# One block of long convolution, mLSTM, adaptive attention and PEER experts

A Trainium2 kernel in raw Bass, and a series of changes to it. Each change is traced through the code, then its result is given.

Each compute engine has a `Queue` with one semaphore: `mark` adds one increment to an instruction, `after` waits for a count, and `enter`, `before`, `here` and `leave` turn step numbers into counts inside a `nc.Fori` loop. Weight tiles are fetched by `nc.sync` into four `ring` slots, gated by `half_used`. In most layers `split` rounds a tile to `w_hi` on ScalarE and takes the remainder `w_lo` on VectorE, and TensorE sums three products in a PSUM bank. The expert layer fills the 128 rows of `acts` in two `activate` calls, the first with whole tiles beside the top-16 search and the second with split tiles. A loop of 16 trips then builds selection rows in `hot1` and `hot2`, multiplies them on TensorE and gates `acts`, after which `add_experts` runs in memory that `five.close()` has released.

## The inputs

The reference program's inputs, by name, type and shape:

~~~text
x: float32 [1, 256, 1024]
norm_mix_pre: float32 [1024]
norm_mix_post: float32 [1024]
norm_mlp_pre: float32 [1024]
norm_mlp_post: float32 [1024]
w_in: float32 [1024, 3600]
b_gates: float32 [16]
conv_w: float32 [3, 2560]
conv_b: float32 [2560]
mlstm_norm_w: float32 [512]
hyena_norm_w: float32 [512]
filt_w1: float32 [33, 64]
filt_b1: float32 [64]
filt_w2: float32 [64, 64]
filt_b2: float32 [64]
filt_w3: float32 [64, 64]
filt_b3: float32 [64]
filt_w4: float32 [64, 2048]
filt_freq: float32 [3, 64]
filt_bias: float32 [2, 512]
w_out: float32 [1024, 1024]
w_mlp_in: float32 [1024, 4096]
w_mlp_out: float32 [4096, 1024]
c_2: float32 [1, 1024]
w_ada_2: float32 [1, 1024, 6144]
b_ada_2: float32 [1, 6144]
norm1_g_2: float32 [1, 1024]
w_in_2: float32 [1, 1024, 2048]
pool_w_2: float32 [1, 4, 128, 128]
pool_scale_2: float32 [1, 512]
w_out_2: float32 [1, 1024, 1024]
norm2_g_2: float32 [1, 1024]
peer_wq_2: float32 [1, 1024, 2048]
peer_subkeys_2: float32 [1, 2, 128, 128]
peer_u_2: float32 [1, 16384, 1024]
peer_v_2: float32 [1, 16384, 1024]
final_g_2: float32 [1024]
~~~

## The kernel

This version passes the check below. Parts that the changes do not touch are left out, as marked.

~~~python
import math
from contextlib import ExitStack
import numpy as np
import concourse.bass as bass
import concourse.mybir as mybir
P = 128
T = 256
TT = T // P
D = 1024
DC = D // P
FF = 4 * D
HALF = 512
HC = HALF // P
M_HEADS = 4
FILTER_EMB, FILTER_HIDDEN = 33, 64
A_HEADS, A_DIM = 8, 64
HEAD_ORDER = (0, 2, 4, 6, 1, 3, 5, 7)
BRANCHES = ((128, 1), (512, 4), (2048, 16))
WINDOWS = (2, 4, 8, 16)
PAD = 16
PEER_HEADS, NKEYS, TOPK = 8, 128, 16
SLOTS = PEER_HEADS * TOPK
GROUPS = 8
N_MOD = 6
EPS = 1e-6
NEG = -1e30
LOWEST = -3.0e38
BESIDE = 28
GROUP = 4
RING = 4
TILE = D
F32 = mybir.dt.float32
F32R = mybir.dt.float32r
U32 = mybir.dt.uint32
ALU = mybir.AluOpType
ACT = mybir.ActivationFunctionType
AX = mybir.AxisListType
STREAM = {}
# ... lines 39 to 43 left out
N_TILES = _at
COLS = {}
# ... lines 46 to 52 left out
N_COLS = _at
CONST = {}
# ... lines 55 to 58 left out
N_CONST = _at
# ... lines 60 to 68 left out
COUNT_AT = A_HEADS * P + A_HEADS * T
ATT_COLS = COUNT_AT + HC * T
class Queue:
    def __init__(self, engine, sem):
        self.engine, self.sem, self.n, self.i, self.per = engine, sem, 32, None, 0
        engine.sem_inc(sem, self.n)
    def after(self, *steps):
        for sem, value in steps:
            self.engine.wait_ge(sem, value)
    def mark(self, instruction):
        instruction.then_inc(self.sem, 1)
        self.n += 1
        return (self.sem, self.n if self.i is None else self.n + self.i * self.per)
    def enter(self, i, per):
        self.i, self.per, self.first = i, per, self.n
    def again(self, i):
        self.i, self.n = i, self.first
    def leave(self, trips):
        assert self.n == self.first + self.per, (self.n - self.first, self.per)
        self.n = self.first + trips * self.per
        self.i = None
        return (self.sem, self.n)
    def before(self, nth):
        assert self.first + nth > self.per
        return (self.sem, self.i * self.per + (self.first + nth - self.per))
    def last(self):
        return (self.sem, self.n)
    def here(self, nth):
        return (self.sem, self.i * self.per + (self.first + nth))
    def last_at(self, back=0):
        return (self.sem, self.i * self.per + (self.n + back))
def build(nc, x_d, tiles_d, u_d, v_d, ada_d, cols_d, const_d, const1_d, att_d, gate_w_d, f1_d, f23_d, f4_d,
          fbias_d, poolw_d, keys_d, out_d):
    ctx = ExitStack()
    with ctx:
        def sem(name):
            return ctx.enter_context(nc.semaphore(name))
        def sb(name, shape, stack=ctx, dt=F32):
            return stack.enter_context(nc.sbuf_tensor(name, [P, *shape], dt))
        PE = Queue(nc.tensor, sem("pe_steps"))
        VE = Queue(nc.vector, sem("vector_steps"))
        SE = Queue(nc.scalar, sem("scalar_steps"))
        GP = Queue(nc.gpsimd, sem("gpsimd_steps"))
        banks = [ctx.enter_context(nc.psum_tensor(f"bank{n}", [P, 512], F32)) for n in range(8)]
        freed = {}
        def free(*numbers):
            PE.after(*(freed[b] for b in numbers if b in freed))
# ... lines 116 to 128 left out
        def col(name, c=0, n=1, rows=P):
            return cols[0:rows, COLS[name] + c:COLS[name] + c + n]
        def col_at(name, c):
            return cols[:, bass.ds(c + COLS[name], 1)]
        def cst(name, n, rows=P):
            return const[0:rows, CONST[name]:CONST[name] + n]
        ident, ones = cst("ident", P), cst("ones", P)
        iota = cst("iota", P)
        eps_col = cst("eps", 1)
        def load(engine, name, out, in_):
            s = sem("loaded_" + name)
            engine.dma_start(out, in_).then_inc(s, 16)
            return (s, 16)
        tables = [0]
        def load_table(function):
            n = tables[0]
            tables[0] += 1
            SE.mark(nc.scalar.activation(table_out[:, n:n + 1], eps_col, function))
# ... lines 147 to 149 left out
        def fetch(k, j, source):
            nc.sync.wait_ge(half_used, 2 * j + 2)
            nc.sync.dma_start(ring[:, k, :], source.rearrange("a p n -> p (a n)")).then_inc(tile_loaded[k], 16)
        def arrived(k, j):
            return (tile_loaded[k], (j - k) * (16 // RING) + 16)
        def used(j, half=1):
            return (half_used, j * 2 + (half + 1 + 2 * RING))
        half_rounded, half_split = sem("half_rounded"), sem("half_split")
        whole = [0]
        def split(k, j, beside=None):
            nc.scalar.wait_ge(*arrived(k, j))
            rest = None
            if beside is not None:
                nc.scalar.wait_ge(*used(j - 2))
                rest = beside()
            for half in range(2):
                at = slice(half * HALF, (half + 1) * HALF)
                nc.scalar.wait_ge(*used(j - 2, half))
                nc.scalar.copy(w_hi[:, k % 2, at], ring[:, k, at]).then_inc(half_rounded, 1)
                nc.vector.wait_ge(half_rounded, (j - whole[0]) * 2 + (half + 1))
                if half == 0 and rest is not None:
                    rest()
                nc.vector.tensor_tensor(w_lo[:, k % 2, at], ring[:, k, at], w_hi[:, k % 2, at],
                                        ALU.subtract).then_inc(half_split, 1)
        def parts_of(j, half):
            return (half_split, (j - whole[0]) * 2 + (half + 1))
        def add_parts(out, weight, moving, start, stop):
            nc.tensor.matmul(out, weight[0], moving[0], start=start, stop=False)
            nc.tensor.matmul(out, weight[0], moving[1], start=False, stop=False)
            return nc.tensor.matmul(out, weight[1], moving[0], start=False, stop=stop)
        def product3(out, k, j, rhs, first=True, last=True, inputs=None):
            for half in range(2):
                PE.after(parts_of(j, half), *(inputs[half:half + 1] if inputs else ()))
                for c in range(half * DC // 2, (half + 1) * DC // 2):
                    at = slice(c * P, (c + 1) * P)
                    mm = add_parts(out, (w_hi[:, k % 2, at], w_lo[:, k % 2, at]), rhs(c), first and c == 0,
                                   last and c == DC - 1)
                mm.then_inc(half_used, 1)
        def block(k, c):
            return ring[:, k, c * P:(c + 1) * P]
        def product(out, k, j, rhs, first=True, last=True):
            PE.after(arrived(k, j))
            for c in range(DC):
                mm = nc.tensor.matmul(out, block(k, c), rhs(c), start=first and c == 0, stop=last and c == DC - 1)
                if c % (DC // 2) == DC // 2 - 1:
                    mm.then_inc(half_used, 1)
        def h_parts(c):
            return h_hi[:, c, :], h_lo[:, c, :]
        def into_parts(src, at, ready):
            SE.after(*ready)
            s = SE.mark(nc.scalar.copy(h_hi[:, at:at + 2, :], src))
            VE.after(s)
            return VE.mark(nc.vector.tensor_tensor(h_lo[:, at:at + 2, :], src, h_hi[:, at:at + 2, :],
                                                   ALU.subtract))
        def linear(name, n, evict, queues, beside=None, last=False, inputs=None):
            trips = n // RING
            base = STREAM[name]
# ... lines 207 to 235 left out
        class Evict:
            def __init__(self, dst, squares):
                self.dst, self.squares, self.steps = dst, squares, 2 if squares else 1
                self.frees = [(SE, self.steps * (k + 1)) for k in range(RING)]
            def __call__(self, k, chunk, psum, done):
                SE.after(done)
                SE.mark(nc.scalar.copy(self.dst[:, bass.ds(chunk, 1), :], psum.unsqueeze(1)))
                if self.squares:
                    add_square(k, psum)
        def copied_layer(name, n, dst, squares=False, last=False, inputs=None):
            evict = Evict(dst, squares)
            queues = [(SE, evict.steps * RING)] + ([(GP, RING)] if squares else [])
            return linear(name, n, evict, queues, last=last, inputs=inputs)
        def values(name, v_sb, scale=None):
            base = STREAM[name]
            for k in range(RING):
# ... lines 252 to 264 left out
                    yield None
            SE.after(used(base + RING - 1))
            for t in range(TT):
                factor = 1.0 if scale is None else scale[:, t:t + 1]
                freed[t] = SE.mark(nc.scalar.activation(v_sb[:, t, :], banks[t][:, :], ACT.Copy, scale=factor))
            yield freed[t]
        def inverse_root(summed, bank, width=D):
            SE.after(summed)
            root = freed[bank] = SE.mark(nc.scalar.activation(rstd[:, :], banks[bank][:, 0:T], ACT.Sqrt,
                                                              bias=eps_col, scale=1.0 / width))
            VE.after(root)
            return VE.mark(nc.vector.reciprocal(rstd[:, :], rstd[:, :]))
        def inverse_rms(bank, ready):
            PE.after(ready)
            free(bank)
            return inverse_root(PE.mark(nc.tensor.matmul(banks[bank][:, 0:T], ones, sumsq[:, :], start=True,
                                                         stop=True)), bank)
        def add_square(k, chunk):
            SE.after(GP.before(k + 1))
            s = SE.mark(nc.scalar.activation(square[:, k, :], chunk, ACT.Square))
            GP.after(s, GP.last_at() if k else GP.before(GP.per))
            GP.mark(nc.gpsimd.tensor_tensor(sumsq[:, :], sumsq[:, :], square[:, k, :], ALU.add))
        def clear_sumsq():
            GP.after(GP.mark(nc.gpsimd.memset(sumsq[:, :], 0.0)))
        def chunk_square(src, c, bank, ready, square=square):
            SE.after(ready)
            if c >= RING:
                SE.after(squared[c - RING])
            else:
                squared.clear() if c == 0 else None
                free(bank)
            PE.after(SE.mark(nc.scalar.activation(square[:, c % RING, :], src[:, c, :], ACT.Square)))
            squared.append(PE.mark(nc.tensor.matmul(banks[bank][:, 0:T], ones, square[:, c % RING, :],
                                                    start=c == 0, stop=c == DC - 1)))
            return squared[-1]
        squared = []
        def part_chunk(src, c, gain, ready, shift=None):
            SE.after(ready)
            rounded = SE.mark(nc.scalar.activation(h_hi[:, c, :], src[:, c, :], ACT.Identity,
                                                   scale=1.0 if gain is None else gain,
                                                   bias=0.0 if shift is None else shift))
            VE.after(rounded)
            if shift is None:
                rest = nc.vector.scalar_tensor_tensor(h_lo[:, c, :], src[:, c, :], gain, h_hi[:, c, :], ALU.mult,
                                                      ALU.subtract)
            else:
                rest = nc.vector.scalar_tensor_tensor(h_lo[:, c, :], src[:, c, :], shift, h_hi[:, c, :], ALU.add,
                                                      ALU.subtract)
            return VE.mark(rest)
        def residual_chunk(y, c, gain):
            GP.after(VE.mark(nc.vector.scalar_tensor_tensor(y[:, c, :], y[:, c, :], gain, rstd[:, :], ALU.mult,
                                                            ALU.mult)))
            return GP.mark(nc.gpsimd.tensor_tensor(xT[:, c, :], xT[:, c, :], y[:, c, :], ALU.add))
        def adaptive_parts(tmp, normed, shift):
            VE.after(normed)
            steps = []
            for c in range(DC):
                s = VE.mark(nc.vector.scalar_tensor_tensor(tmp[:, c, :], xT[:, c, :], gain[:, c:c + 1], rstd[:, :],
                                                           ALU.mult, ALU.mult))
                if c:
                    steps.append(part_chunk(tmp, c - 1, None, products, modulation(shift, c - 1)))
                products = s
            steps.append(part_chunk(tmp, DC - 1, None, products, modulation(shift, DC - 1)))
            return [steps[DC // 2 - 1], steps[DC - 1]]
        def modulation(n, c):
            return mod[:, n * DC + c:n * DC + c + 1]
        def adaptive_gain(name, scale):
            return VE.mark(nc.vector.scalar_tensor_tensor(gain[:, :], mod[:, scale * DC:(scale + 1) * DC], 1.0,
                                                          col(name, 0, DC), ALU.add, ALU.mult))
        loaded_x = load(nc.sync, "x", xT[:, :, :], x_d)
        loaded_const = load(nc.scalar, "const", const[:, :], const_d)
        loaded_cols = load(nc.scalar, "cols", cols[:, :], cols_d)
# ... lines 337 to 340 left out
        with ExitStack() as one:
# ... lines 342 to 362 left out
            def c1v(name, n, rows=P):
                return c1[0:rows, CONST1[name]:CONST1[name] + n]
# ... lines 365 to 388 left out
            def filter_layer(n, lhsT, rhs, ready):
                H = FILTER_HIDDEN
# ... lines 391 to 423 left out
            scaled = square
            def taps(k, at, ready):
                dst, z = cv_room[:, bass.ds(at, 1), :], scaled[:, k:k + 1, :]
                SE.after(ready)
# ... lines 428 to 438 left out
                def __call__(self, k, chunk, psum, done):
                    VE.after(done, VE.before(3 * k + 6) if k < RING - 1 else VE.here(3))
                    VE.mark(nc.vector.tensor_tensor(scaled[:, k, :], psum, rstd[:, :], ALU.mult))
                    taps((k - 1) % RING, chunk, VE.here(3 * k - 2) if k else VE.before(3 * RING - 2))
# ... lines 443 to 469 left out
            rows = {n: sb(n, [2, T], one) for n in ("lf", "row_a", "csum", "cgate", "peak", "negm")}
            def row(name):
                return rows[name][0:M_HEADS, :, :]
            PE.after(gates_ready)
# ... lines 474 to 484 left out
            def bank_row(b):
                return banks[b][0:M_HEADS, :].rearrange("p (d t) -> p d t", d=2)
# ... lines 487 to 498 left out
            def along(name, d):
                return rows[name][0:M_HEADS, 0, :] if d == 0 else rows[name][0:M_HEADS, 1, ::-1]
# ... lines 501 to 529 left out
            for order in range(2):
                for d, dst in ((0, kf), (1, kb)):
                    for t in range(TT):
# ... lines 533 to 538 left out
                        s = freed[b] = VE.mark(nc.vector.tensor_tensor(dst[:, order, t, :], banks[b][:, :],
                                                                       window[:, t, :], ALU.mult))
            nc.gpsimd.wait_ge(*s)
            nc.gpsimd.dma_start(kb[0:1, :, 0, :], fbias_d).then_inc(fbias_s, 16)
            zx = scratch[:, :, :].rearrange("p (a b c) n -> p a b (c n)", a=2, b=TT)
            for n in range(2):
# ... lines 545 to 553 left out
            zx_ready = s
            def forward(z, ready):
                PE.after(ready)
                free(0, 1, 2, 3)
                done = []
                for f in range(TT):
                    at = slice(f * P, (f + 1) * P)
                    for b, mat in ((2 * f, fwd_cos), (2 * f + 1, fwd_sin)):
                        for t in range(TT):
                            mm = nc.tensor.matmul(banks[b][:, :], mat[:, t, at], z[:, t, :], start=t == 0,
                                                  stop=t == TT - 1)
                    done.append(PE.mark(mm))
                return done
            transformed = forward(zx[:, 0, :, :], zx_ready)
            VE.after((fbias_s, 16))
            s1 = VE.mark(nc.vector.tensor_tensor(ks[:, :, :, :], kf[:, :, :, :], kb[:, :, :, :], ALU.add))
            s2 = VE.mark(nc.vector.tensor_tensor(kf[:, :, :, :], kf[:, :, :, :], kb[:, :, :, :], ALU.subtract))
            PE.after(s2)
            spec_r = [sb(f"spec_r{o}", [TT, HALF], one) for o in range(2)]
            spec_i = [sb(f"spec_i{o}", [TT, HALF], one) for o in range(2)]
            spec_n = [sb(f"spec_n{o}", [HALF], one) for o in range(2)]
            spectra = {}
            def spectrum(dst, matrix, src, b):
                free(b)
                for t in range(TT):
                    mm = nc.tensor.matmul(banks[b][:, :], matrix(t), src(t), start=t == 0, stop=t == TT - 1)
                mm = PE.mark(mm)
                SE.after(mm)
                freed[b] = SE.mark(nc.scalar.copy(dst, banks[b][:, :]))
                return freed[b]
            def filter_spectra(o):
                for f in range(TT):
                    at = slice(f * P, (f + 1) * P)
                    spectrum(spec_r[o][:, f, :], lambda t: fwd_cos[:, t, at], lambda t: ks[:, o, t, :], 4)
                    m = (lambda t: fwd_sin_a[:, t, :]) if f == 0 else (lambda t: fwd_sin[:, t, at])
                    spectrum(spec_i[o][:, f, :], m, lambda t: kf[:, o, t, :], 5)
                spectra[o] = spectrum(spec_n[o][:, :], lambda t: fwd_cos_a[:, t, :], lambda t: ks[:, o, t, :], 6)
# ... lines 591 to 593 left out
            def multiply_spectra(order, done):
                VE.after(spectra[order])
                for f in range(TT):
                    re, im = banks[2 * f][:, :], banks[2 * f + 1][:, :]
                    k_r, k_i = spec_r[order][:, f, :], spec_i[order][:, f, :]
                    k_n = spec_n[order][:, :] if f == 0 else k_r
                    VE.after(done[f])
                    VE.mark(nc.vector.tensor_tensor(yr[:, f, :], re, k_r, ALU.mult))
                    s1 = VE.mark(nc.vector.tensor_tensor(prod[:, f, :], im, k_i, ALU.mult))
                    VE.mark(nc.vector.tensor_tensor(yi[:, f, :], re, k_i, ALU.mult))
                    VE.after(s1)
                    s2 = VE.mark(nc.vector.tensor_tensor(yr[:, f, :], yr[:, f, :], prod[:, f, :], ALU.subtract))
                    freed[2 * f] = s2
                    VE.after(s2)
                    s3 = freed[2 * f + 1] = VE.mark(nc.vector.tensor_tensor(prod[:, f, :], im, k_n, ALU.mult))
                    VE.after(s3)
                    s4 = VE.mark(nc.vector.tensor_tensor(yi[:, f, :], yi[:, f, :], prod[:, f, :], ALU.add))
                return s4
            filter_spectra(0)
            s4 = multiply_spectra(0, transformed)
            filter_spectra(1)
            k_tok = sb("wts", [TT, 2 * T], one)
            guard = sb("guard", [2 * T], one)
            parts = sb("parts", [2 * T], one)
            hm = mixT[:, 0:HC, :]
            def mlstm_head(h):
                scores, peaks, negms, gate = banks[4], banks[5], banks[6], banks[7]
                den = peaks
                PE.after(qk_ready, rows_ready)
                free(4, 5, 6, 7)
                for t in range(TT):
                    mm = nc.tensor.matmul(scores[:, t * T:(t + 1) * T], cv[:, 16 + h, t * P:(t + 1) * P],
                                          cv[:, 12 + h, :], start=True, stop=True)
                sel = c1v("head_rows", M_HEADS * P, M_HEADS)[:, h * P:(h + 1) * P]
                nc.tensor.matmul(peaks[:, :], sel, rows["peak"][0:M_HEADS, :, :], start=True, stop=True)
                mm = PE.mark(nc.tensor.matmul(negms[:, :], sel, rows["negm"][0:M_HEADS, :, :], start=True,
                                              stop=True))
                split((h + 1) % RING, STREAM["ogate"] + h + 1)
                product3(gate[:, 0:T], h, STREAM["ogate"] + h, h_parts)
                VE.after(mm, ccol_ready)
                SE.after(mm)
                for t in range(TT):
                    s = freed[5] = VE.mark(nc.vector.tensor_tensor(k_tok[:, t, :], peaks[:, :], dir_mask[:, t, :],
                                                                   ALU.add))
                    SE.after(s)
                    for d in range(2):
                        at = (d * TT + t) * M_HEADS + h
                        e = SE.mark(nc.scalar.activation(k_tok[:, t, d * T:(d + 1) * T],
                                                         k_tok[:, t, d * T:(d + 1) * T], ACT.Exp,
                                                         bias=ccol[:, at:at + 1]))
                    VE.after(e)
                    s = VE.mark(nc.vector.scalar_tensor_tensor(
                        k_tok[:, t, :].rearrange("p (d n) -> p d n", d=2),
                        scores[:, t * T:(t + 1) * T].unsqueeze(1).to_broadcast([P, 2, T]), float(P) ** -0.5,
                        k_tok[:, t, :].rearrange("p (d n) -> p d n", d=2), ALU.mult, ALU.mult))
                g = freed[6] = SE.mark(nc.scalar.activation(guard[:, :], negms[:, :], ACT.Exp))
                VE.after(used(STREAM["ogate"] + h))
                freed[7] = VE.mark(nc.vector.tensor_tensor(og[:, h, :], gate[:, 0:T], rstd[:, :], ALU.mult))
                PE.after(s)
                for t in range(TT):
                    mm = nc.tensor.matmul(den[:, :], ones, k_tok[:, t, :], start=t == 0, stop=t == TT - 1)
                summed = PE.mark(mm)
                for t in range(TT):
                    mm = nc.tensor.matmul(scores[:, :], v_sb[:, t, h * P:(h + 1) * P], k_tok[:, t, :],
                                          start=t == 0, stop=t == TT - 1)
                nums = PE.mark(mm)
                VE.after(summed, g)
                s = VE.mark(nc.vector.scalar_tensor_tensor(parts[:, :], den[:, :], -1.0, guard[:, :], ALU.mult,
                                                           ALU.max))
                VE.after(s)
                s = VE.mark(nc.vector.tensor_tensor(parts[:, :], den[:, :], parts[:, :], ALU.max))
                VE.after(s)
                freed[5] = s
# ... lines 667 to 692 left out
            group_root = {"head": rows["lf"][:, 0, :], "group": rows["row_a"][:, 0, :]}
            def add_group_squares(name, bank, src, c, sq, ready):
                SE.after(ready)
                PE.after(SE.mark(nc.scalar.activation(sq[:, c, :], src[:, c, :], ACT.Square)))
# ... lines 697 to 699 left out
                return PE.mark(nc.tensor.matmul(banks[bank][0:GROUPS, 0:T], sums, sq[:, c, :], start=c == 0,
                                                stop=c == HC - 1))
            def inverse_roots(name, bank, summed, n):
                SE.after(summed)
                root = group_root[name][0:GROUPS, :]
                freed[bank] = SE.mark(nc.scalar.activation(root, banks[bank][0:GROUPS, 0:T], ACT.Sqrt,
                                                           bias=eps_col[0:GROUPS, :], scale=1.0 / n))
                VE.after(freed[bank])
                return VE.mark(nc.vector.reciprocal(root, root))
            def group_normalise(name, src, dst_at, room, gain_name, ready):
                PE.after(ready)
                free(room, room + 1)
# ... lines 712 to 766 left out
        with ExitStack() as two:
# ... lines 768 to 770 left out
            NQ = N_MOD * D // (2 * RING)
# ... lines 772 to 781 left out
            def added(half, b):
                return VE.before(b + 1 if half else 2 * b + 2)
            def ada_load(half, i, b):
                q = RING * half + b
                for step in (begun, added(half, b)):
                    nc.sync.wait_ge(*step)
                nc.sync.dma_start(ada_w[b][:, :], ada_d[bass.ds(i, 1), :, q * NQ:(q + 1) * NQ]
                                  .rearrange("a p n -> p (a n)")).then_inc(ada_loaded[b], 16)
            def ada_add(half, i, b):
                VE.after(added(half, b))
                q = RING * half + b
                VE.after((ada_loaded[b], i * 16 + 16 + half * DC * 16))
                dst = acc[:, q * NQ:(q + 1) * NQ]
                VE.mark(nc.vector.scalar_tensor_tensor(dst, ada_w[b][:, :], sc[:, bass.ds(i, 1)], dst,
                                                       ALU.mult, ALU.add))
# ... lines 797 to 859 left out
        with ExitStack() as three:
# ... lines 861 to 891 left out
            def scores(t, first_bank):
                S = (t + 1) * P
# ... lines 894 to 910 left out
                return s
            def exponentials(t, ready):
                p, st = probs[t], stats[t]
                VE.after(ready)
                VE.after(VE.mark(nc.vector.tensor_reduce(st[:, 0, :], p[:, :, :], AX.X, ALU.max)))
                s = VE.mark(nc.vector.tensor_scalar(st[:, 0, :], st[:, 0, :], -1.0, None, ALU.mult))
                SE.after(s)
                for h in range(A_HEADS):
                    s = SE.mark(nc.scalar.activation(p[:, h, :], p[:, h, :], ACT.Exp, bias=st[:, 0, h:h + 1],
                                                     accum_out=st[:, 1, h:h + 1]))
                return s
            def divide_by_sums(t, ready):
                p, st = probs[t], stats[t]
                VE.after(ready)
                VE.after(VE.mark(nc.vector.reciprocal(st[:, 2, :], st[:, 1, :])))
                return VE.mark(nc.vector.tensor_tensor(p[:, :, :], p[:, :, :], st[:, 2, :].unsqueeze(2)
                                                       .to_broadcast([P, A_HEADS, (t + 1) * P]), ALU.mult))
            def transpose_probs(t, room, ready):
                PE.after(ready)
                for k in range(t + 1):
                    for g in range(2):
                        b = room[2 * k + g]
                        free(b)
                        for n in range(4):
                            mm = nc.tensor.transpose(banks[b][:, n * P:(n + 1) * P],
                                                     probs[t][:, 4 * g + n, k * P:(k + 1) * P], ident)
                        SE.after(PE.mark(mm))
                        freed[b] = SE.mark(nc.scalar.copy(pT[t][:, k, 4 * g:4 * g + 4, :],
                                                          banks[b][:, :].rearrange("p (h s) -> p h s", h=4)))
                return freed[b]
            out_banks = (6, 7)
            def attend(t, ready):
                PE.after(ready)
                for n, h in enumerate(HEAD_ORDER):
# ... lines 945 to 951 left out
            VE.after(loaded_att)
            value_tiles = values("value2", v_sb)
            biased = scores(1, 2)
            next(value_tiles)
            exps = exponentials(1, biased)
            next(value_tiles)
            biased = scores(0, 2)
            next(value_tiles)
            normed = divide_by_sums(1, exps)
            v_ready = next(value_tiles)
            load_table(ACT.Exp)
            exps = exponentials(0, biased)
            transposed = transpose_probs(1, (0, 1, 4, 5), normed)
            normed = divide_by_sums(0, exps)
            VE.after(up_ready, padded)
            for g in range(HC):
                src = up[:, g, :]
                for n in range(g + 1):
                    dst, w = sums[n % 2], 2**n
                    s = VE.mark(nc.vector.tensor_tensor(dst[:, PAD:PAD + T], src[:, PAD:PAD + T],
                                                        src[:, PAD - w:PAD + T - w], ALU.add))
                    VE.after(s)
                    src = dst[:, :]
# ... lines 975 to 1012 left out
            clear_sumsq()
            x_ready, _, summed = linear("out2", DC, AddGated(), [(VE, RING), (SE, RING), (GP, RING)],
                                        inputs=h_ready)
            VE.after(x_ready, adaptive_gain("norm2", 4))
            h_ready = adaptive_parts(scratch, inverse_rms(5, summed), 3)
            SE.after(h_ready[1])
        before_peer.close()
        acts = sb("acts", [NKEYS, T])
        pq = acts[:, 0:2 * PEER_HEADS, :]
        keys = sb("keys", [2, P])
        slotT = sb("slotT", [3, T + GROUP])
        def view(at, a, b):
            return acts[:, at:at + DC, :].rearrange("p n t -> p (n t)").rearrange("p (a b) -> p a b", a=a)
        score, second = view(96, 2 * PEER_HEADS, NKEYS), view(104, 2 * PEER_HEADS, NKEYS)
        left = view(112, 2 * PEER_HEADS, NKEYS)
        h_whole = view(120, DC, T)
        GP.after(h_ready[1], SE.last(), PE.last())
        loaded_keys = load(nc.gpsimd, "keys", keys[:, :, :], keys_d)
        (pq_ready,) = copied_layer("peer_q", 2 * PEER_HEADS, pq, last=True, inputs=h_ready)
        PE.after(pq_ready, loaded_keys)
        with ExitStack() as four:
# ... lines 1034 to 1060 left out
            PE.after(scores_ready, whole_ready)
            def activate(first, n, in_parts):
                base = N_TILES + first
                with nc.Fori(0, n // RING) as i:
                    SE.enter(i, RING)
                    for k in range(RING):
                        fetch(k, base + i * RING + k, u_d[bass.ds(i * RING + first + k, 1)])
                    for k in range(RING):
                        j = base + i * RING + k
                        PE.after(SE.before(k + 1))
                        if in_parts:
                            split((k + 1) % RING, j + 1)
                            product3(banks[k][:, 0:T], k, j, h_parts)
                        else:
                            product(banks[k][:, 0:T], k, j, lambda c: h_whole[:, c, :])
                        SE.after(used(j))
                        SE.mark(nc.scalar.activation(acts[:, bass.ds(i * RING + first + k, 1), :],
                                                     banks[k][:, 0:T].unsqueeze(1), ACT.Gelu))
                return SE.leave(n // RING)
            load_table(ACT.Gelu)
            activate(0, BESIDE, False)
            whole[0] += BESIDE
            def top16(n, src, rest, values, indices, ready):
                VE.after(*ready)
                for r in range(n):
# ... lines 1086 to 1097 left out
            def eight(a):
                return lambda r, half: a[:, r, 8 * half:8 * half + 8]
            for t in range(TT):
# ... lines 1101 to 1128 left out
                pairs4 = left[:, :, :].rearrange("p r k -> p (r k)").rearrange("p (h a b) -> p h a b", a=TOPK,
                                                                              b=TOPK)
                count = iota[:, 0:TOPK].unsqueeze(1).unsqueeze(1).to_broadcast([P, PEER_HEADS, TOPK, TOPK])
                for c in range(2):
                    place = pos_f[:, c, :, :].unsqueeze(3).to_broadcast([P, PEER_HEADS, TOPK, TOPK])
                    table = k4[:, :, c, :].unsqueeze(2).to_broadcast([P, PEER_HEADS, TOPK, TOPK])
                    s = VE.mark(nc.vector.tensor_tensor(pairs4, place, count, ALU.is_equal))
                    VE.after(s)
                    s = VE.mark(nc.vector.tensor_tensor(pairs4, pairs4, table, ALU.mult))
                    VE.after(s)
                    s = VE.mark(nc.vector.tensor_reduce(
                        slot[:, 2 * c, :].rearrange("p (h k) -> p h k", h=PEER_HEADS), pairs4, AX.X, ALU.add))
                    VE.after(s)
            split(0, N_TILES + BESIDE)
            SE.after(s)
            flat = best2[:, :, :, :].rearrange("p t h k -> p (t h) k")
            s = SE.mark(nc.scalar.activation(flat, flat, ACT.Exp))
            VE.after(s)
            zs = zsum[:, :, :].rearrange("p t h -> p (t h)")
            s = VE.mark(nc.vector.tensor_reduce(zs, flat, AX.X, ALU.add))
            VE.after(s)
            s = VE.mark(nc.vector.reciprocal(zs, zs))
            VE.after(s)
            for t in range(TT):
                s = VE.mark(nc.vector.tensor_tensor(
                    slot2[:, t, 1, :].rearrange("p (h k) -> p h k", h=PEER_HEADS), best2[:, t, :, :],
                    zsum[:, t, :].unsqueeze(2).to_broadcast([P, PEER_HEADS, TOPK]), ALU.mult))
            load_table(ACT.Gelu)
            acts_ready = activate(BESIDE, NKEYS - BESIDE, True)
            PE.after(s)
            for t in range(TT):
                free(4 + t)
                for n in range(3):
                    mm = nc.tensor.transpose(banks[4 + t][:, n * P:(n + 1) * P], slot2[:, t, n, :], ident)
                mm = PE.mark(mm)
                VE.after(mm)
                slots_ready = freed[4 + t] = VE.mark(nc.vector.tensor_copy(
                    slotT[:, 0:3, t * P:(t + 1) * P], banks[4 + t][:, 0:3 * P].rearrange("p (n k) -> p n k", n=3)))
        BODY = 4
        five = ctx.enter_context(ExitStack())
        hot1 = [sb(f"hot1_{b}", [GROUP, NKEYS], five) for b in range(2)]
        hot2 = [sb(f"hot2_{b}", [GROUP, NKEYS], five) for b in range(BODY)]
        now = sb("now", [2, BODY * GROUP], five)
        def gated_rows(b, group, *wait_for):
            VE.after(*wait_for)
            for n in range(GROUP):
                at = group * GROUP + n
                VE.mark(nc.vector.tensor_scalar(hot1[b][:, n, :], iota, now[:, 0, at:at + 1],
                                                now[:, 1, at:at + 1], ALU.is_equal, ALU.mult))
        GP.after(slots_ready)
        VE.after(slots_ready, acts_ready)
        PE.after(acts_ready)
        free(*range(BODY))
        gated_rows(0, 0, VE.mark(nc.vector.tensor_copy(now[:, :, 0:GROUP], slotT[:, 0:2, 0:GROUP])))
        VE.mark(nc.vector.memset(slotT[:, :, T:T + GROUP], 0.0))
        VE.after(VE.last())
        per = GROUP + 1
        trips = T // (BODY * GROUP)
        with nc.Fori(0, trips) as i:
            PE.enter(i, BODY)
            VE.enter(i, 1 + BODY * per)
            GP.enter(i, BODY)
            SE.enter(i, 2 * BODY)
            VE.after(VE.before(BODY * per))
            VE.after(VE.mark(nc.vector.tensor_copy(now[:, :, :],
                                                   slotT[:, 0:2, bass.ds(i * (BODY * GROUP) + GROUP, BODY * GROUP)])))
            for b in range(BODY):
                at = i * (BODY * GROUP) + b * GROUP
                made1 = VE.before(BODY * per) if b == 0 else VE.here(b * per)
                GP.after(PE.before(b + 1))
                diff = GP.mark(nc.gpsimd.tensor_tensor(
                    hot2[b][:, :, :], iota.unsqueeze(1).to_broadcast([P, GROUP, NKEYS]),
                    slotT[:, 2, bass.ds(at, GROUP)].unsqueeze(2).to_broadcast([P, GROUP, NKEYS]), ALU.subtract))
                SE.after(diff)
                SE.after(SE.mark(nc.scalar.activation(hot2[b][:, :, :], hot2[b][:, :, :], ACT.Square)))
                made2 = SE.mark(nc.scalar.activation(hot2[b][:, :, :], hot2[b][:, :, :], ACT.Relu, scale=-1.0,
                                                     bias=1.0))
                PE.after(made1, made2, VE.before((b + 1) * per + 1))
                for n in range(GROUP):
                    mm = nc.tensor.matmul(banks[b][:, n * P:(n + 1) * P], hot2[b][:, n, :], hot1[b % 2][:, n, :],
                                          start=True, stop=True)
                ahead = PE.before(BODY) if b == 0 else PE.last_at()
                multiplied = PE.mark(mm)
                gated_rows((b + 1) % 2, b, ahead)
                VE.after(multiplied)
                dst = acts[:, :, bass.ds(at, GROUP)]
                VE.mark(nc.vector.tensor_tensor(dst, banks[b][:, :].rearrange("p (n e) -> p e n", n=GROUP), dst,
                                                ALU.mult))
        PE.leave(trips)
        gated = VE.leave(trips)
        GP.leave(trips)
        SE.leave(trips)
        PE.after(gated)
        zeros = cst("zeros", HALF)
        for b in range(4):
            nc.tensor.matmul(banks[b][:, :], zeros[:, 0:P], zeros, start=True, stop=False, skip_group_check=True)
        base = N_TILES + NKEYS
        five.close()
        g_hi, g_lo = sb("g_hi", [2, T], dt=F32R), sb("g_lo", [2, T], dt=F32R)
        def split_acts(k, n):
            src = acts[:, bass.ds(n, 1), :]
            b = slice(k % 2, k % 2 + 1)
            nc.scalar.copy(g_hi[:, b, :], src)
            return lambda: nc.vector.tensor_tensor(g_lo[:, b, :], src, g_hi[:, b, :], ALU.subtract)
        load_table(ACT.Sqrt)
        SE.after(gated)
        VE.after(SE.mark(nc.scalar.copy(g_hi[:, 0:1, :], acts[:, 0:1, :])))
        PE.after(VE.mark(nc.vector.tensor_tensor(g_lo[:, 0:1, :], acts[:, 0:1, :], g_hi[:, 0:1, :], ALU.subtract)))
        def add_experts(i, follow=True):
            for k in range(RING):
                fetch(k, base + i * RING + k, v_d[bass.ds(i * RING + k, 1)])
            for k in range(RING):
                j = base + i * RING + k
                if follow or k < RING - 1:
                    split((k + 1) % RING, j + 1, lambda: split_acts(k + 1, i * RING + k + 1))
                product_of_half_banks(k, j, (g_hi[:, k % 2, :], g_lo[:, k % 2, :]))
        def product_of_half_banks(k, j, gates):
# ... lines 1246 to 1277 left out
def constants():
    def pack(table, n_cols, parts):
        out = np.zeros((P, n_cols), np.float32)
        for name, a in parts.items():
            a = np.asarray(a, np.float64).astype(np.float32)
            out[:a.shape[0], table[name]:table[name] + a.shape[1]] = a
        return out
# ... lines 1285 to 1292 left out
    head_sums = np.tile((np.arange(HC)[:, None] == np.arange(GROUPS) // 2).reshape(1, -1), (P, 1))
    const = pack(CONST, N_CONST, {
        "ident": np.eye(P), "ones": np.ones((P, P)),
        "iota": np.tile(lanes, (P, 1)), "eps": np.full((P, 1), EPS),
# ... lines 1297 to 1307 left out
    def by_tile(a):
        return a.reshape(TT, P, -1).transpose(1, 0, 2).reshape(P, -1)
# ... lines 1310 to 1332 left out
    for n in range(TT):
        S = (n + 1) * P
# ... lines 1335 to 1341 left out
    att.append(np.tile(counts.reshape(1, -1), (P, 1)))
    return const, const1, np.concatenate(att, axis=1).astype(np.float32)
def kernel(**inputs):
# ... lines 1345 to 1347 left out
    def by_chunk(w):
        return w.reshape(DC, P, -1, P).transpose(2, 1, 0, 3).reshape(-1, P, TILE)
    def by_rows(w):
        return w.reshape(RING, 2, P, HALF).transpose(0, 2, 1, 3).reshape(RING, P, TILE)
# ... lines 1352 to 1360 left out
    def put(name, v, rows=P):
        v = v.reshape(-1, rows).T
        cols[:rows, COLS[name]:COLS[name] + v.shape[1]] = v
# ... lines 1364 to 1393 left out
    args = [nc.dram_tensor(k, v.shape, F32, kind="ExternalInput").ap() for k, v in arrays.items()]
    args.append(nc.dram_tensor("out", (P, DC, T), F32, kind="ExternalOutput").ap())
# ... lines 1396 to 1399 left out
~~~

## The check

Each version is built for the chip and then run in the instruction-level simulator with its race detector on. The run must end, and the outputs must be finite and agree with the reference within bounds. A version can fail by a data race (a PSUM bank conflict among them), a semaphore race, a deadlock, NaN or inf, wrong values, a read of memory that it has not written, or a refusal by the build. The simulator fills memory that was never written with NaN and refuses most reads of bytes that still belong to an earlier tile.

## Change 1, to the kernel above

~~~diff
--- before.py
+++ after.py
@@ -25,7 +25,7 @@
 EPS = 1e-6
 NEG = -1e30
 LOWEST = -3.0e38
-BESIDE = 28
+BESIDE = 36
 GROUP = 4
 RING = 4
 TILE = D
@@ -1139,7 +1139,6 @@
                     s = VE.mark(nc.vector.tensor_reduce(
                         slot[:, 2 * c, :].rearrange("p (h k) -> p h k", h=PEER_HEADS), pairs4, AX.X, ALU.add))
                     VE.after(s)
-            split(0, N_TILES + BESIDE)
             SE.after(s)
             flat = best2[:, :, :, :].rearrange("p t h k -> p (t h) k")
             s = SE.mark(nc.scalar.activation(flat, flat, ACT.Exp))
@@ -1154,6 +1153,7 @@
                     slot2[:, t, 1, :].rearrange("p (h k) -> p h k", h=PEER_HEADS), best2[:, t, :, :],
                     zsum[:, t, :].unsqueeze(2).to_broadcast([P, PEER_HEADS, TOPK]), ALU.mult))
             load_table(ACT.Gelu)
+            split(0, N_TILES + BESIDE)
             acts_ready = activate(BESIDE, NKEYS - BESIDE, True)
             PE.after(s)
             for t in range(TT):
@@ -1168,52 +1168,52 @@
         five = ctx.enter_context(ExitStack())
         hot1 = [sb(f"hot1_{b}", [GROUP, NKEYS], five) for b in range(2)]
         hot2 = [sb(f"hot2_{b}", [GROUP, NKEYS], five) for b in range(BODY)]
-        now = sb("now", [2, BODY * GROUP], five)
-        def gated_rows(b, group, *wait_for):
+        def against_keys(row, at):
+            shape = [P, GROUP, NKEYS]
+            return (iota.unsqueeze(1).to_broadcast(shape),
+                    slotT[:, row, bass.ds(at, GROUP)].unsqueeze(2).to_broadcast(shape))
+        def one_hot(b, at, *wait_for):
             VE.after(*wait_for)
-            for n in range(GROUP):
-                at = group * GROUP + n
-                VE.mark(nc.vector.tensor_scalar(hot1[b][:, n, :], iota, now[:, 0, at:at + 1],
-                                                now[:, 1, at:at + 1], ALU.is_equal, ALU.mult))
+            return VE.mark(nc.vector.tensor_tensor(hot1[b][:, :, :], *against_keys(0, at), ALU.is_equal))
+        def gate_rows(queue, b, at, ready):
+            queue.after(ready)
+            gate = slotT[:, 1, bass.ds(at, GROUP)].unsqueeze(2).to_broadcast([P, GROUP, NKEYS])
+            return queue.mark(queue.engine.tensor_tensor(hot1[b][:, :, :], hot1[b][:, :, :], gate, ALU.mult))
+        VE.after(VE.mark(nc.vector.memset(slotT[:, :, T:T + GROUP], 0.0)))
         GP.after(slots_ready)
         VE.after(slots_ready, acts_ready)
         PE.after(acts_ready)
         free(*range(BODY))
-        gated_rows(0, 0, VE.mark(nc.vector.tensor_copy(now[:, :, 0:GROUP], slotT[:, 0:2, 0:GROUP])))
-        VE.mark(nc.vector.memset(slotT[:, :, T:T + GROUP], 0.0))
-        VE.after(VE.last())
-        per = GROUP + 1
+        gate_rows(GP, 0, 0, one_hot(0, 0))
+        PRODUCTS, VE_PER, GP_PER = (3, 5, 8, 10), 10, 6
         trips = T // (BODY * GROUP)
         with nc.Fori(0, trips) as i:
             PE.enter(i, BODY)
-            VE.enter(i, 1 + BODY * per)
-            GP.enter(i, BODY)
+            VE.enter(i, VE_PER)
+            GP.enter(i, GP_PER)
             SE.enter(i, 2 * BODY)
-            VE.after(VE.before(BODY * per))
-            VE.after(VE.mark(nc.vector.tensor_copy(now[:, :, :],
-                                                   slotT[:, 0:2, bass.ds(i * (BODY * GROUP) + GROUP, BODY * GROUP)])))
+            rows_made = GP.before(GP_PER)
             for b in range(BODY):
                 at = i * (BODY * GROUP) + b * GROUP
-                made1 = VE.before(BODY * per) if b == 0 else VE.here(b * per)
                 GP.after(PE.before(b + 1))
-                diff = GP.mark(nc.gpsimd.tensor_tensor(
-                    hot2[b][:, :, :], iota.unsqueeze(1).to_broadcast([P, GROUP, NKEYS]),
-                    slotT[:, 2, bass.ds(at, GROUP)].unsqueeze(2).to_broadcast([P, GROUP, NKEYS]), ALU.subtract))
+                diff = GP.mark(nc.gpsimd.tensor_tensor(hot2[b][:, :, :], *against_keys(2, at), ALU.subtract))
                 SE.after(diff)
                 SE.after(SE.mark(nc.scalar.activation(hot2[b][:, :, :], hot2[b][:, :, :], ACT.Square)))
                 made2 = SE.mark(nc.scalar.activation(hot2[b][:, :, :], hot2[b][:, :, :], ACT.Relu, scale=-1.0,
                                                      bias=1.0))
-                PE.after(made1, made2, VE.before((b + 1) * per + 1))
+                PE.after(rows_made, made2, VE.before(PRODUCTS[b]))
                 for n in range(GROUP):
                     mm = nc.tensor.matmul(banks[b][:, n * P:(n + 1) * P], hot2[b][:, n, :], hot1[b % 2][:, n, :],
                                           start=True, stop=True)
                 ahead = PE.before(BODY) if b == 0 else PE.last_at()
                 multiplied = PE.mark(mm)
-                gated_rows((b + 1) % 2, b, ahead)
+                rows_made = one_hot((b + 1) % 2, at + GROUP, ahead)
+                rows_made = gate_rows(GP if b % 2 else VE, (b + 1) % 2, at + GROUP, rows_made)
                 VE.after(multiplied)
                 dst = acts[:, :, bass.ds(at, GROUP)]
                 VE.mark(nc.vector.tensor_tensor(dst, banks[b][:, :].rearrange("p (n e) -> p e n", n=GROUP), dst,
                                                 ALU.mult))
+                assert VE.n == VE.first + PRODUCTS[b]
         PE.leave(trips)
         gated = VE.leave(trips)
         GP.leave(trips)
~~~

The change raises `BESIDE` to 36, moves the `split` after `load_table`, and builds `hot1` with `one_hot` plus a multiply in `gate_rows` that alternates between GP and VE. Two things are to be checked: whether the counts in `PRODUCTS`, `VE_PER` and `GP_PER` match the marks of each trip, and whether every `hot1` access is complete before `g_hi` and `g_lo` are written after `five.close()`.

One trip marks VE with a `one_hot` and a product for every `b`, plus a gate multiply for `b` 0 and 2. The products fall on steps 3, 5, 8 and 10, as in `PRODUCTS`, and `VE_PER` is 10. GP marks four `diff` steps (1, 2, 4, 5) and the gates of `b` 1 and 3 (steps 3 and 6), so `GP_PER` is 6. The counts match.

`hot1[0]` and `g_hi` both take 2048 bytes per partition, and `g_hi` is the first buffer allocated after `five.close()`, so it lies where `hot1[0]` lay. In the last trip, `b` = 3 gates `hot1[0]` on GP as step 6, behind VE step 9. VE step 10 waits only for `multiplied`; that matmul read `hot1[1]` and depends on GP through step 5.

Step 6 is awaited only by the next trip's `rows_made = GP.before(GP_PER)`, and no trip follows. The value of `GP.leave(trips)` is dropped. `SE.after(gated)` covers VE step 10, so ScalarE copies into `g_hi` while GP's multiply may still be writing those bytes.

Verdict: it fails with a data race.

Result: the version failed with a data race.

~~~text
RaceCondition: Single-core race (core 0)
WRITE(g_hi) without proper synchronization with prior op WRITE(hot1_0) which is Pool instruction #218, but this WRITE is only synchronized with Pool instructions through #217.
Prior Instruction I-6650 :  PL TensorTensor out=[dt.float32@hot1_0_set:[[512, 128], [1, 512]]] in=[dt.float32@hot1_0_set:[[512, 128], [1, 512]], dt.float32@slotT_set:R[Pool_tmp_6655][[780, 128], [1, 4], [0, 128]]] op=AluOpType.mult  update:S[gpsimd_steps]++1
Current Instruction I-6680 : ACT TensorCopy wait:S[vector_steps]>=879 out=[dt.float32r@g_hi_set:[[512, 128], [1, 256]]] in=[dt.float32@acts_set:[[32768, 128], [1, 256]]]  update:S[scalar_steps]++1
~~~

## Change 2, to the kernel above

~~~diff
--- before.py
+++ after.py
@@ -25,7 +25,7 @@
 EPS = 1e-6
 NEG = -1e30
 LOWEST = -3.0e38
-BESIDE = 28
+BESIDE = 36
 GROUP = 4
 RING = 4
 TILE = D
@@ -1139,7 +1139,6 @@
                     s = VE.mark(nc.vector.tensor_reduce(
                         slot[:, 2 * c, :].rearrange("p (h k) -> p h k", h=PEER_HEADS), pairs4, AX.X, ALU.add))
                     VE.after(s)
-            split(0, N_TILES + BESIDE)
             SE.after(s)
             flat = best2[:, :, :, :].rearrange("p t h k -> p (t h) k")
             s = SE.mark(nc.scalar.activation(flat, flat, ACT.Exp))
@@ -1154,6 +1153,7 @@
                     slot2[:, t, 1, :].rearrange("p (h k) -> p h k", h=PEER_HEADS), best2[:, t, :, :],
                     zsum[:, t, :].unsqueeze(2).to_broadcast([P, PEER_HEADS, TOPK]), ALU.mult))
             load_table(ACT.Gelu)
+            split(0, N_TILES + BESIDE)
             acts_ready = activate(BESIDE, NKEYS - BESIDE, True)
             PE.after(s)
             for t in range(TT):
@@ -1168,55 +1168,55 @@
         five = ctx.enter_context(ExitStack())
         hot1 = [sb(f"hot1_{b}", [GROUP, NKEYS], five) for b in range(2)]
         hot2 = [sb(f"hot2_{b}", [GROUP, NKEYS], five) for b in range(BODY)]
-        now = sb("now", [2, BODY * GROUP], five)
-        def gated_rows(b, group, *wait_for):
+        def against_keys(row, at):
+            shape = [P, GROUP, NKEYS]
+            return (iota.unsqueeze(1).to_broadcast(shape),
+                    slotT[:, row, bass.ds(at, GROUP)].unsqueeze(2).to_broadcast(shape))
+        def one_hot(b, at, *wait_for):
             VE.after(*wait_for)
-            for n in range(GROUP):
-                at = group * GROUP + n
-                VE.mark(nc.vector.tensor_scalar(hot1[b][:, n, :], iota, now[:, 0, at:at + 1],
-                                                now[:, 1, at:at + 1], ALU.is_equal, ALU.mult))
+            return VE.mark(nc.vector.tensor_tensor(hot1[b][:, :, :], *against_keys(0, at), ALU.is_equal))
+        def gate_rows(queue, b, at, ready):
+            queue.after(ready)
+            gate = slotT[:, 1, bass.ds(at, GROUP)].unsqueeze(2).to_broadcast([P, GROUP, NKEYS])
+            return queue.mark(queue.engine.tensor_tensor(hot1[b][:, :, :], hot1[b][:, :, :], gate, ALU.mult))
+        VE.after(VE.mark(nc.vector.memset(slotT[:, :, T:T + GROUP], 0.0)))
         GP.after(slots_ready)
         VE.after(slots_ready, acts_ready)
         PE.after(acts_ready)
         free(*range(BODY))
-        gated_rows(0, 0, VE.mark(nc.vector.tensor_copy(now[:, :, 0:GROUP], slotT[:, 0:2, 0:GROUP])))
-        VE.mark(nc.vector.memset(slotT[:, :, T:T + GROUP], 0.0))
-        VE.after(VE.last())
-        per = GROUP + 1
+        gate_rows(GP, 0, 0, one_hot(0, 0))
+        PRODUCTS, VE_PER, GP_PER = (3, 5, 8, 10), 10, 6
         trips = T // (BODY * GROUP)
         with nc.Fori(0, trips) as i:
             PE.enter(i, BODY)
-            VE.enter(i, 1 + BODY * per)
-            GP.enter(i, BODY)
+            VE.enter(i, VE_PER)
+            GP.enter(i, GP_PER)
             SE.enter(i, 2 * BODY)
-            VE.after(VE.before(BODY * per))
-            VE.after(VE.mark(nc.vector.tensor_copy(now[:, :, :],
-                                                   slotT[:, 0:2, bass.ds(i * (BODY * GROUP) + GROUP, BODY * GROUP)])))
+            rows_made = GP.before(GP_PER)
             for b in range(BODY):
                 at = i * (BODY * GROUP) + b * GROUP
-                made1 = VE.before(BODY * per) if b == 0 else VE.here(b * per)
                 GP.after(PE.before(b + 1))
-                diff = GP.mark(nc.gpsimd.tensor_tensor(
-                    hot2[b][:, :, :], iota.unsqueeze(1).to_broadcast([P, GROUP, NKEYS]),
-                    slotT[:, 2, bass.ds(at, GROUP)].unsqueeze(2).to_broadcast([P, GROUP, NKEYS]), ALU.subtract))
+                diff = GP.mark(nc.gpsimd.tensor_tensor(hot2[b][:, :, :], *against_keys(2, at), ALU.subtract))
                 SE.after(diff)
                 SE.after(SE.mark(nc.scalar.activation(hot2[b][:, :, :], hot2[b][:, :, :], ACT.Square)))
                 made2 = SE.mark(nc.scalar.activation(hot2[b][:, :, :], hot2[b][:, :, :], ACT.Relu, scale=-1.0,
                                                      bias=1.0))
-                PE.after(made1, made2, VE.before((b + 1) * per + 1))
+                PE.after(rows_made, made2, VE.before(PRODUCTS[b]))
                 for n in range(GROUP):
                     mm = nc.tensor.matmul(banks[b][:, n * P:(n + 1) * P], hot2[b][:, n, :], hot1[b % 2][:, n, :],
                                           start=True, stop=True)
                 ahead = PE.before(BODY) if b == 0 else PE.last_at()
                 multiplied = PE.mark(mm)
-                gated_rows((b + 1) % 2, b, ahead)
+                rows_made = one_hot((b + 1) % 2, at + GROUP, ahead)
+                rows_made = gate_rows(GP if b % 2 else VE, (b + 1) % 2, at + GROUP, rows_made)
                 VE.after(multiplied)
                 dst = acts[:, :, bass.ds(at, GROUP)]
                 VE.mark(nc.vector.tensor_tensor(dst, banks[b][:, :].rearrange("p (n e) -> p e n", n=GROUP), dst,
                                                 ALU.mult))
+                assert VE.n == VE.first + PRODUCTS[b]
         PE.leave(trips)
         gated = VE.leave(trips)
-        GP.leave(trips)
+        hot_free = GP.leave(trips)
         SE.leave(trips)
         PE.after(gated)
         zeros = cst("zeros", HALF)
@@ -1231,7 +1231,7 @@
             nc.scalar.copy(g_hi[:, b, :], src)
             return lambda: nc.vector.tensor_tensor(g_lo[:, b, :], src, g_hi[:, b, :], ALU.subtract)
         load_table(ACT.Sqrt)
-        SE.after(gated)
+        SE.after(gated, hot_free)
         VE.after(SE.mark(nc.scalar.copy(g_hi[:, 0:1, :], acts[:, 0:1, :])))
         PE.after(VE.mark(nc.vector.tensor_tensor(g_lo[:, 0:1, :], acts[:, 0:1, :], g_hi[:, 0:1, :], ALU.subtract)))
         def add_experts(i, follow=True):
~~~

The change raises `BESIDE`, moves the `split`, builds `hot1` with `one_hot` and an alternating `gate_rows`, and makes SE wait on `gated` and `hot_free`. Two things are to be checked: whether the waits at `five.close()` cover every access to the memory that `g_hi` and `g_lo` take over, and whether `rows_made` names the last write of the `hot1` buffer each matmul reads.

GP gates only `hot1[0]`, before the loop and at `b` 1 and 3; VE gates only `hot1[1]`, at `b` 0 and 2. GP's final mark is step 6 of trip 16, and `hot_free` is `first + trips * 6`, exactly that mark. `gated` is VE step 10 of trip 16, a product that waited for `multiplied`. The Trainium skill's TensorE page states that MATMULs complete in program order, so every matmul's read of `hot1` and `hot2` is over by then, and those matmuls had waited for ScalarE's `made2`. `SE.after(gated, hot_free)` precedes the copy into `g_hi`, and the `g_lo` subtraction waits for that copy. All accesses are covered.

At `b` = 0 the matmul reads `hot1[0]`, and `GP.before(GP_PER)` is `first` in trip 0, the gate before the loop, and step 6 of the previous trip later. At `b` = 1 it reads `hot1[1]` behind VE step 2, at `b` = 2 `hot1[0]` behind GP step 3, at `b` = 3 `hot1[1]` behind VE step 7. Each is a gate that itself waited for its `one_hot`, so `rows_made` is always the last write.

Verdict: it passes the check.

Result: the version passed the check.

## Change 3, on top of change 2

~~~diff
--- before.py
+++ after.py
@@ -1020,7 +1020,7 @@
         acts = sb("acts", [NKEYS, T])
         pq = acts[:, 0:2 * PEER_HEADS, :]
         keys = sb("keys", [2, P])
-        slotT = sb("slotT", [3, T + GROUP])
+        slotT = sb("slotT", [4, T + GROUP])
         def view(at, a, b):
             return acts[:, at:at + DC, :].rearrange("p n t -> p (n t)").rearrange("p (a b) -> p a b", a=a)
         score, second = view(96, 2 * PEER_HEADS, NKEYS), view(104, 2 * PEER_HEADS, NKEYS)
@@ -1164,6 +1164,9 @@
                 VE.after(mm)
                 slots_ready = freed[4 + t] = VE.mark(nc.vector.tensor_copy(
                     slotT[:, 0:3, t * P:(t + 1) * P], banks[4 + t][:, 0:3 * P].rearrange("p (n k) -> p n k", n=3)))
+            VE.after(slots_ready)
+            slots_ready = VE.mark(nc.vector.tensor_scalar(slotT[:, 3, 0:T], slotT[:, 1, 0:T], -1.0, None,
+                                                          ALU.mult))
         BODY = 4
         five = ctx.enter_context(ExitStack())
         hot1 = [sb(f"hot1_{b}", [GROUP, NKEYS], five) for b in range(2)]
@@ -1175,48 +1178,46 @@
         def one_hot(b, at, *wait_for):
             VE.after(*wait_for)
             return VE.mark(nc.vector.tensor_tensor(hot1[b][:, :, :], *against_keys(0, at), ALU.is_equal))
-        def gate_rows(queue, b, at, ready):
-            queue.after(ready)
-            gate = slotT[:, 1, bass.ds(at, GROUP)].unsqueeze(2).to_broadcast([P, GROUP, NKEYS])
-            return queue.mark(queue.engine.tensor_tensor(hot1[b][:, :, :], hot1[b][:, :, :], gate, ALU.mult))
         VE.after(VE.mark(nc.vector.memset(slotT[:, :, T:T + GROUP], 0.0)))
         GP.after(slots_ready)
+        SE.after(slots_ready)
         VE.after(slots_ready, acts_ready)
         PE.after(acts_ready)
         free(*range(BODY))
-        gate_rows(GP, 0, 0, one_hot(0, 0))
-        PRODUCTS, VE_PER, GP_PER = (3, 5, 8, 10), 10, 6
+        one_hot(0, 0)
+        per = 2
         trips = T // (BODY * GROUP)
         with nc.Fori(0, trips) as i:
             PE.enter(i, BODY)
-            VE.enter(i, VE_PER)
-            GP.enter(i, GP_PER)
+            VE.enter(i, BODY * per)
+            GP.enter(i, BODY)
             SE.enter(i, 2 * BODY)
-            rows_made = GP.before(GP_PER)
             for b in range(BODY):
                 at = i * (BODY * GROUP) + b * GROUP
+                made1 = VE.before(BODY * per - 1) if b == 0 else VE.last_at(-1)
                 GP.after(PE.before(b + 1))
                 diff = GP.mark(nc.gpsimd.tensor_tensor(hot2[b][:, :, :], *against_keys(2, at), ALU.subtract))
                 SE.after(diff)
                 SE.after(SE.mark(nc.scalar.activation(hot2[b][:, :, :], hot2[b][:, :, :], ACT.Square)))
-                made2 = SE.mark(nc.scalar.activation(hot2[b][:, :, :], hot2[b][:, :, :], ACT.Relu, scale=-1.0,
-                                                     bias=1.0))
-                PE.after(rows_made, made2, VE.before(PRODUCTS[b]))
+                for n in range(GROUP):
+                    made2 = nc.scalar.activation(hot2[b][:, n, :], hot2[b][:, n, :], ACT.Relu,
+                                                 scale=slotT[:, 3, bass.ds(at + n, 1)],
+                                                 bias=slotT[:, 1, bass.ds(at + n, 1)])
+                made2 = SE.mark(made2)
+                PE.after(made1, made2, VE.before((b + 1) * per))
                 for n in range(GROUP):
                     mm = nc.tensor.matmul(banks[b][:, n * P:(n + 1) * P], hot2[b][:, n, :], hot1[b % 2][:, n, :],
                                           start=True, stop=True)
                 ahead = PE.before(BODY) if b == 0 else PE.last_at()
                 multiplied = PE.mark(mm)
-                rows_made = one_hot((b + 1) % 2, at + GROUP, ahead)
-                rows_made = gate_rows(GP if b % 2 else VE, (b + 1) % 2, at + GROUP, rows_made)
+                one_hot((b + 1) % 2, at + GROUP, ahead)
                 VE.after(multiplied)
                 dst = acts[:, :, bass.ds(at, GROUP)]
                 VE.mark(nc.vector.tensor_tensor(dst, banks[b][:, :].rearrange("p (n e) -> p e n", n=GROUP), dst,
                                                 ALU.mult))
-                assert VE.n == VE.first + PRODUCTS[b]
         PE.leave(trips)
         gated = VE.leave(trips)
-        hot_free = GP.leave(trips)
+        GP.leave(trips)
         SE.leave(trips)
         PE.after(gated)
         zeros = cst("zeros", HALF)
@@ -1231,7 +1232,7 @@
             nc.scalar.copy(g_hi[:, b, :], src)
             return lambda: nc.vector.tensor_tensor(g_lo[:, b, :], src, g_hi[:, b, :], ALU.subtract)
         load_table(ACT.Sqrt)
-        SE.after(gated, hot_free)
+        SE.after(gated)
         VE.after(SE.mark(nc.scalar.copy(g_hi[:, 0:1, :], acts[:, 0:1, :])))
         PE.after(VE.mark(nc.vector.tensor_tensor(g_lo[:, 0:1, :], acts[:, 0:1, :], g_hi[:, 0:1, :], ALU.subtract)))
         def add_experts(i, follow=True):
~~~

The change stores the negated gate in a fourth row of `slotT` and applies the gate in four per-row Relu activations on `hot2`, removing `gate_rows`. Two things are to be checked: whether the single mark after the four Relu activations covers all of `hot2[b]`, and whether `made1` covers the `one_hot` write that each matmul reads, on the first trip as on later ones.

After `ACT.Square`, SE waits for its own mark. Four Relu activations then write the rows `hot2[b][:, n, :]`, and only the fourth carries the mark. The Trainium skill's TensorE page calls ScalarE's queue strict FIFO, so the fourth runs last and `made2` stands behind all four rows.

A trip marks VE eight times: `one_hot` on steps 1, 3, 5, 7 and products on 2, 4, 6, 8. At `b` = 0 `made1` is `VE.before(7)`. On later trips that is step 7 of the previous trip, the `one_hot` into `hot1[0]`, followed by product 8. Before trip 0 no product follows: the last VE marks are the memset and then `one_hot(0, 0)`, whose mark equals `first`. `VE.before(7)` there gives `first + 7 - 8`, one short, which is the memset.

The other waits do not help. `VE.before((b + 1) * per)` is `first - 6`, `made2` depends on GP's `diff` and `slots_ready`, and `acts_ready` belongs to SE. The first trip's first matmul can read `hot1[0]` before `one_hot(0, 0)` has finished writing it.

Verdict: it fails with a data race.

Result: the version failed with a data race.

~~~text
RaceCondition: Single-core race (core 0)
READ(hot1_0) without proper synchronization with prior op WRITE(hot1_0) which is DVE instruction #1154, but this READ is only synchronized with DVE instructions through #1153.
Prior Instruction I-6400 : DVE TensorTensor wait:S[scalar_steps]>=443 out=[dt.float32@hot1_0_set:[[512, 128], [1, 512]]] in=[dt.float32@const_set+256:[[897, 128], [0, 4], [1, 128]], dt.float32@slotT_set:[[1040, 128], [1, 4], [0, 128]]] op=AluOpType.is_equal  update:S[vector_steps]++1
Current Instruction I-6508 :  PE Matmult wait:S[vector_steps]>=R[PE_tmp_6505] out=[dt.float32@bank0_set:[[512, 128], [1, 128]]] in=[dt.float32@hot1_0_set:[[512, 128], [1, 128]], dt.float32@hot2_0_set:[[512, 128], [1, 128]]] start_tensor_calc=True stop_tensor_calc=True tile_size=(128, 128) tile_position=(0, 0) 
~~~
